# Transformer layer: two FFNs around an MLA and differential-attention mixer

A Trainium2 kernel in Tile, and a series of changes to it. Each change is traced through the code, then its result is given.

The kernel runs a gated feed-forward block, a mixer of latent and differential attention with gates, and a second feed-forward block, with layer norms between them. Every fp32 operand of a projection is split into a high and a low float32r part, and `products` accumulates their matmuls in PSUM banks; `Pair.seven` computes part of many projections with seven block products instead of eight, and `plain` or `project` units do the rest. `Plan` strings units into one list per block, `later` and `at` hang smaller jobs on them, and loads and `split` steps run ahead of the products. Most large SBUF tiles share the tag `act` with `SLOTS` = 41 slots, many small ones `tmp` with 6, and PSUM tiles `bank` with 8; intermediate rows are parked in DRAM tiles. The framework derives all semaphores from the traced accesses, so the order of tracing decides what a reader sees, and the slot counts decide whether a tile can be placed.

## The inputs

The reference program's inputs, by name, type and shape:

~~~text
x: float32 [1, 256, 2048]
positions: int32 [1, 256]
ln1_g: float32 [1, 2048]
ln1_b: float32 [1, 2048]
ffn1_w_gate: float32 [1, 2048, 5632]
ffn1_w_up: float32 [1, 2048, 5632]
ffn1_w_down: float32 [1, 5632, 2048]
w_in: float32 [1, 2048, 8256]
mla_q_norm_g: float32 [1, 512]
mla_w_uq: float32 [1, 512, 1536]
mla_kv_norm_g: float32 [1, 512]
mla_w_uk: float32 [1, 512, 1024]
mla_w_uv: float32 [1, 512, 1024]
diff_lambda_q1: float32 [1, 128]
diff_lambda_k1: float32 [1, 128]
diff_lambda_q2: float32 [1, 128]
diff_lambda_k2: float32 [1, 128]
diff_subln_g: float32 [1, 256]
w_branch_mla: float32 [1, 1024, 2048]
w_branch_diff: float32 [1, 1024, 2048]
w_out: float32 [1, 2048, 2048]
ln2_g: float32 [1, 2048]
ln2_b: float32 [1, 2048]
ffn2_w_gate: float32 [1, 2048, 5632]
ffn2_w_up: float32 [1, 2048, 5632]
ffn2_w_down: float32 [1, 5632, 2048]
ln3_g: float32 [1, 2048]
ln3_b: float32 [1, 2048]
~~~

## The kernel

This version passes the check below. Parts that the changes do not touch are left out, as marked.

~~~python
import heapq
import math
from collections import deque
from contextlib import ExitStack
import concourse.bass as bass
import concourse.tile as tile
from concourse import mybir
from concourse.masks import make_identity
from concourse._compat import with_exitstack
F32 = mybir.dt.float32
F32R = mybir.dt.float32r
I32 = mybir.dt.int32
AF = mybir.ActivationFunctionType
ALU = mybir.AluOpType
AX = mybir.AxisListType
P = 128
T = 256
D = 2048
DFF = 5632
KD = D // P
KF = DFF // P
RANK = 512
ROPE = 64
HALF = ROPE // 2
MH = 8
DH = 4
DV = 256
G = 2
SLOTS = 41
LAG = 7
RING = 10
PRIOR = 300
WARM = 16
ALPHA = 2.0 ** 0.25
LN_EPS = 1e-5
RMS_EPS = 1e-6
LAMBDA_INIT = 0.8 - 0.6 * math.exp(-0.0)
MLA_SCALE = 192 ** -0.5
DIFF_SCALE = 128 ** -0.5
SLOPES = [2.0 ** (-2.0 * (h + 1)) for h in range(DH)]
NEG = -3.0e38
MAGIC = 12582912.0
INV_2PI = 0.15915494309189535
HALF_PI = math.pi / 2.0
PI_LO = 3.1415925
# ... lines 46 to 54 left out
def layer_kernel(ctx: ExitStack, tc: tile.TileContext, a: dict, out: bass.AP):
    nc = tc.nc
    V, S, GP, PE = nc.vector, nc.scalar, nc.gpsimd, nc.tensor
    const = ctx.enter_context(tc.tile_pool(name="const", bufs=1))
    wpool = ctx.enter_context(tc.tile_pool(name="wpool", bufs=1))
    apool = ctx.enter_context(tc.tile_pool(name="apool", bufs=1))
    small = ctx.enter_context(tc.tile_pool(name="small", bufs=1))
    psum = ctx.enter_context(tc.tile_pool(name="psum", bufs=1, space=bass.MemoryType.PSUM))
    uid = [0]
    def nm(s):
        uid[0] += 1
        return f"{s}_{uid[0]}"
    def act_tile(shape, dt=F32, name="act"):
        return apool.tile(shape, dt, tag="act", name=nm(name), bufs=SLOTS)
    def tmp_tile(shape, name="tmp", dt=F32):
        return small.tile(shape, dt, tag="tmp", name=nm(name), bufs=6)
    def sm(n, name="sm", dt=F32):
        return small.tile([P, n], dt, tag="sm", name=nm(name), bufs=24)
    def mm_bank(name="mm"):
        return psum.tile([P, 512], F32, tag="bank", name=nm(name), bufs=8)
    def tr_bank(name="tr"):
        return mm_bank(name)
    ident = const.tile([P, P], F32, name="ident")
    make_identity(nc, ident)
    warm = tr_bank()
    mask = const.tile([P, 384], F32, name="mask")
# ... lines 81 to 85 left out
    step = [0]
    def later(n, fn):
        uid[0] += 1
        heapq.heappush(todo, (step[0] + n, uid[0], fn))
    def tick():
        step[0] += 1
        while todo and todo[0][0] <= step[0]:
            heapq.heappop(todo)[2]()
    def flush():
        while todo:
            heapq.heappop(todo)[2]()
# ... lines 97 to 104 left out
        def raw(self, q):
            if q not in self.raws:
                self.raws[q] = act_tile([P, 2, 512], F32, self.name + "raw")
            return self.raws[q]
        def quad(self, q, b):
            if (q, b) not in self.tiles:
                self.tiles[q, b] = act_tile([P, 2, 4, P], F32R, self.name)
            t = self.tiles[q, b]
            return t[:, 0], t[:, 1]
        def put(self, q, b, src, i0=0, n=4):
            hi, lo = self.quad(q, b)
            hi, lo = hi[:, i0:i0 + n, :], lo[:, i0:i0 + n, :]
            if len(src.shape) == 4:
                hi, lo = (v.rearrange("p k (i c) -> p k i c", i=4) for v in (hi, lo))
            split(hi, lo, src)
            self.ready.update((4 * q + i0 + i, b) for i in range(n))
        def at(self, which, k, b):
            assert (k, b) in self.ready, (self.name, k, b)
            return self.tiles[k // 4, b][:, which, k % 4, :]
        def sevens(self, d, blocks=False):
            ra, rc = self.raw(2 * d), self.raw(2 * d + 1)
            at = self.forms.setdefault(d, {})
            st = {}
            def k_first(v):
                return v.rearrange("p (k i c) -> p k i c", k=4, i=4) if blocks else v
            def of_raw(r, b):
                return r[:, b, :].rearrange("p (i k c) -> p k i c", i=4, k=4) if blocks else r[:, b, :]
            def keep(p, hi, lo):
                at[p] = [v.rearrange("p (k t) -> p k t", k=4) for v in (hi, lo)]
            def sums():
                a0, a1, c0, c1 = (of_raw(r, b) for r in (ra, rc) for b in range(2))
                fa = st["a"] = act_tile([P, 2, 512], F32, "fa")
                fb = st["b"] = act_tile([P, 2, 512], F32, "fb")
                f5, f6, f7, f3 = (k_first(f[:, i, :]) for f in (fa, fb) for i in range(2))
                for out, in0, in1 in ((f5, a1, c1), (f7, a1, a0), (f6, a0, f5), (f3, c0, f6)):
                    V.tensor_tensor(out=out, in0=in0, in1=in1, op=ALU.subtract)
            def pair(src, p0, p1):
                hi, lo = (act_tile([P, 2, 512], F32R, "xs") for _ in range(2))
                if src is None and blocks:
                    for b in range(2):
                        split(k_first(hi[:, b, :]), k_first(lo[:, b, :]), of_raw(rc, b))
                else:
                    split(hi, lo, rc if src is None else src)
                for i, p in enumerate((p0, p1)):
                    keep(p, hi[:, i, :], lo[:, i, :])
            def minus():
                t = act_tile([P, 2, 512], F32R, "xs")
                n = tmp_tile([P, 512], "neg")
                S.mul(k_first(n), of_raw(ra, 0), -1.0)
                split(t[:, 0, :], t[:, 1, :], n)
                keep(1, t[:, 0, :], t[:, 1, :])
            return [minus, lambda: pair(None, 2, 4), sums, lambda: pair(st["a"], 5, 6), lambda: pair(st["b"], 7, 3)]
    def split(hi, lo, src):
        S.copy(hi, src)
        V.tensor_tensor(out=lo, in0=src, in1=hi.bitcast(F32), op=ALU.subtract)
# ... lines 160 to 162 left out
    ahead = [0, 0]
    def set_ring(n):
        while len(ring) > n:
            ring.pop(0)
        while len(ring) < n:
            ring.insert(0, [act_tile([P, 1024], F32R, "wring") for _ in range(2)])
    def catch_up(n):
        while len(behind) > n:
            behind.popleft()()
# ... lines 172 to 187 left out
    def look(n_loaded, n_prepared):
        ahead[:] = [n_loaded, n_prepared]
        advance(n_loaded, n_prepared)
# ... lines 191 to 200 left out
    def next_pair():
# ... lines 202 to 205 left out
        return pair
    def products(o, xs, pair, first, last):
        wh, wl = pair
        whole = [(x, wh[:, g, :]) for g, (xh, xl) in enumerate(xs) for x in (xh, xl)]
# ... lines 210 to 212 left out
    def project(w, x, k_tiles, width, done, k0=0, hook=None):
# ... lines 214 to 222 left out
        def one(j):
            st = {}
            def load():
                st["raw"] = wpool.tile([P, G * width], F32, tag="raw", name=nm("raw"), bufs=4)
                nc.sync.dma_start(st["raw"], w[j])
            def prep():
                pair = [t[:, :G * width] for t in next_pair()]
                split(*pair, st["raw"])
                st["pair"] = [t.rearrange("p (g n) -> p g n", g=G) for t in pair]
# ... lines 232 to 236 left out
    PLACES = {"chain": {1: "X", 6: "X", 7: "X", 5: "Z", 2: "Y", 4: "W", 3: "Z", (0, 0): "Y", (0, 1): "W",
# ... lines 238 to 242 left out
    class Plan:
        def __init__(self):
            self.items, self.before, self.attached, self.made = [], {}, {}, {}
        def at(self, i, fn, inline=False):
            assert i >= 0, i
            (self.before if inline else self.attached).setdefault(i, []).append(fn)
        def ahead_of(self, i, fn):
            self.made.setdefault(i, []).append(fn)
        def run(self):
# ... lines 252 to 257 left out
    def one_lag():
        lag[0] = 0
        catch_up(0)
        set_ring(6)
        look(3, 4)
    class Pair:
        def __init__(self, x, ws, kind, widths=(512, 512)):
            self.x, self.w, self.kind, self.widths = x, ws, kind, widths
            self.places = PLACES[kind]
            self.banks = {}
            self.blocks = {}
            self.seen = set()
            self.k0 = 0
        def bank(self, what):
            n = self.places[what]
            first = n not in self.banks
            if first:
                self.banks[n] = mm_bank()
            return self.banks[n], first
        def seven(self, d, p, then=None):
            fresh = {1: ("A", 0, 0), 2: ("E", 0, 2), 3: ("D", 1, 2)}
            src = {1: "A", 5: "A", 6: "A", 4: "A", 2: "E", 3: "D", 7: "D"}[p]
            joins = {6: "D", 4: "E"}
            adds = {1: "A", 6: "D"}
            def one(s):
                st = {}
                def load():
                    n, n0, o = fresh[p]
                    t = self.blocks[n, s] = act_tile([P, 1024], F32, "sraw")
                    nc.sync.dma_start(t, self.w[n0][4 * d + o + s])
                def prep():
                    t = self.blocks[src, s]
                    if p in joins:
                        V.tensor_tensor(out=t, in0=t, in1=self.blocks[joins[p], s], op=ALU.add)
                    pair = next_pair()
                    split(*pair, t)
                    st["pair"] = [v.rearrange("p (g n) -> p g n", g=G) for v in pair]
                    if p in adds:
                        nc.gpsimd.dma_start(self.blocks[adds[p], s], self.w[1][4 * d + s], accum_op=ALU.add)
                def now():
                    o, first = self.bank(p)
                    xh, xl = self.x.forms[d][p]
                    products(o, [(xh[:, 2 * s + g], xl[:, 2 * s + g]) for g in range(G)], st["pair"], first, s == 1)
                    if s == 1 and then is not None:
                        then()
                unit(load if p in fresh else None, prep, now)
            return [lambda s=s: one(s) for s in range(2)]
        def plain(self, n, j, then=None, apart=False):
            return [lambda: self.plain_unit(n, j, then, apart)]
        def plain_unit(self, n, j, then, apart):
            st = {}
            width = self.widths[n]
            def load():
                st["raw"] = wpool.tile([P, G * width], F32, tag="raw", name=nm("raw"), bufs=4)
                nc.sync.dma_start(st["raw"], self.w[n][j])
            def prep():
                pair = [v[:, :G * width] for v in next_pair()]
                split(*pair, st["raw"])
                st["pair"] = [v.rearrange("p (g n) -> p g n", g=G) for v in pair]
            def half(b):
                o, first = self.bank((n, b))
                ks = [self.k0 + 2 * j + g for g in range(G)]
                products(o[:, :width], [(self.x.at(0, k, b), self.x.at(1, k, b)) for k in ks], st["pair"], first, True)
                if then is not None:
                    then(b)
            if apart:
                unit(load, prep, lambda: half(0), lambda: half(1))
            else:
                unit(load, prep, lambda: (half(0), half(1)))
    def snapshots():
        ts = [act_tile([P, 2, 512], F32, "snap") for _ in range(2)]
        return [t[:, i, :] for t in ts for i in range(2)]
    ORDER = (1, 2, None, 5, None, 3, 6, None, 4, 7, None)
    EVEN = (1, None, 2, None, 3, None, 5, None, (6, 0), None, (6, 1), None, 4, None, 7)
    def weave(order, sevens, plains):
        plains = list(plains)
        sparse = len(plains) < order.count(None)
        r, seen = [], 0
        for i in order:
            if i is None:
                seen += 1
                if not sparse or seen % 2 == 0:
                    r.append(plains.pop(0))
            elif isinstance(i, int):
                r += sevens[i]
            else:
                r.append(sevens[i[0]][i[1]])
        return r + plains
    def group(x, w0, w1, done):
        pr = Pair(x, (w0, w1), "chain")
        bk = pr.banks
        end = KD // G
        st = {}
        def snap(i, n):
            def f():
                if "t" not in st:
                    st["t"] = snapshots()
                S.copy(st["t"][i], bk[n])
            return f
        def last0(b):
            done(0, b, bk["YW"[b]], st["t"][2 * b], ALU.subtract)
        def last1(b):
            if b == 0:
                done(1, 0, bk["Z"], st["t"][1], ALU.add)
            else:
                done(1, 1, bk["X"], st["t"][3], ALU.add)
        thens = {1: snap(0, "X"), 6: snap(1, "X"), 7: snap(2, "X"), 5: snap(3, "Z")}
        sevens = {p: pr.seven(0, p, thens.get(p)) for p in range(1, 8)}
        plains = [f for n, last in enumerate((last0, last1)) for j in range(4, end)
                  for f in pr.plain(n, j, last if j == end - 1 else None)]
        return weave(ORDER, sevens, plains)
    def opening(x, ws, done, widths=(512, 512)):
        pr = Pair(x, ws, "open", widths)
        end = KD // G
        def last(n):
            return lambda b: done(n, b, pr.banks[("YW", "ZV", "XQ")[n][b]])
        return [f for q in range(KD // 4) for n in range(len(ws)) for j in (2 * q, 2 * q + 1)
                for f in pr.plain(n, j, last(n) if j == end - 1 else None, True)]
    def rows_to_quad(src, b, x, q, gain=None, shift=None):
        t = tr_bank()
        for i in range(4):
            PE.transpose(t[:, i * P:(i + 1) * P], src[:, i * P:(i + 1) * P], ident)
        if gain is not None:
            full = x.raw(q)[:, b, :] if q in x.kept else tmp_tile([P, 512], "full")
            for i in range(4):
                k = 4 * q + i
# ... lines 384 to 387 left out
    def rstd(v, eps, n, between=None):
# ... lines 389 to 393 left out
        V.tensor_scalar(out=w, in0=v, scalar1=eps, scalar2=-4.0, op0=ALU.add, op1=ALU.mult)
        if between is not None:
            between()
        y = sm(n, "y")
        V.reciprocal(y, sd)
        t = sm(n, "t")
        if n == 1:
            V.scalar_tensor_tensor(out=t, in0=y, scalar=w, in1=y, op0=ALU.mult, op1=ALU.mult)
        else:
            y2 = sm(n, "y2")
            V.tensor_tensor(out=y2, in0=y, in1=y, op=ALU.mult)
# ... lines 405 to 407 left out
        return f
    def halves(residual, prior, gap, got, done=None, raw=False):
        rows = {}
        def row(i, h):
            t = rows[i, h] = act_tile([P, 1024], F32, "gb")
            nc.gpsimd.dma_start(t, prior[i][0:1, h * 1024:(h + 1) * 1024].partition_broadcast(P))
            later(6, lambda: S.mul(t, t, ALPHA))
        def fetch(b, h):
            t = act_tile([P, 1024], F32, "z")
            nc.gpsimd.dma_start(t, residual[b, :, h * 1024:(h + 1) * 1024])
            got(b, h, t)
            if raw:
                later(8, lambda: S.mul(t, t, ALPHA))
            if prior is None:
                return
            for i, op in ((0, ALU.mult), (1, ALU.add)):
                later(7 + i, lambda i=i, op=op: V.tensor_tensor(out=t, in0=t, in1=rows[i, h], op=op))
            if done is not None:
                later(9, lambda: done(b, h, t))
        n = 0
        for h in range(2):
            jobs = [] if prior is None else [lambda i=i, h=h: row(i, h) for i in range(2)]
            for f in jobs + [lambda b=b, h=h: fetch(b, h) for b in range(2)]:
                later(n, f)
                n += gap
    def polish(res, prior):
        def back(b, h, t):
            nc.gpsimd.dma_start(res[b, :, h * 1024:(h + 1) * 1024], t)
        halves(res, prior, 12, lambda b, h, t: None, back)
    class LayerNorm:
        def __init__(self, scale, residual, last, each, x=None, cols=None, prior=None, raw=False):
# ... lines 439 to 441 left out
            if cols is not None:
                self.cols = [small.tile([P, KD], F32, tag="cols", name=nm("cols"), bufs=4) for _ in range(2)]
# ... lines 444 to 446 left out
            self.z = [[None, None], [None, None]]
            def got(b, h, t):
                self.z[b][h] = t
            halves(residual, prior, 8 if prior is None else 3, got, raw=raw)
            self.rows = last
            self.gb = None
            self.stats = [small.tile([P, 4, 6], F32, tag="bn", name=nm("bn"), bufs=4) for _ in range(2)]
        def take_row(self, i, h):
            if self.gb is None:
                self.gb = [[None, None], [None, None]]
            t = self.gb[i][h] = act_tile([P, 1024], F32, "gb")
            nc.gpsimd.dma_start(t, self.rows[i][0:1, h * 1024:(h + 1) * 1024].partition_broadcast(P))
        def at(self, c, b):
            return self.z[b][c // 2][:, (c % 2) * 512:(c % 2) * 512 + 512]
        def join(self, c, b, src, sign):
            z = self.at(c, b)
            V.scalar_tensor_tensor(out=z, in0=src, scalar=sign * self.scale, in1=z, op0=ALU.mult, op1=ALU.add)
        def evac(self, c, b, bank):
            z = self.at(c, b)
            with tc.high_priority(offset=PRIOR):
# ... lines 467 to 474 left out
                if c == 3:
                    self.normalise(b)
            if c == 3 and self.cols is not None:
                self.turn(b)
        def normalise(self, b):
            mv = sm(2, "mv")
            V.bn_aggr(mv, self.stats[b].rearrange("p a s -> p (a s)"))
            zs = [self.at(c, b) for c in range(4)]
            if self.cols is None:
                gs, bs = ([self.gb[i][c // 2][:, (c % 2) * 512:(c % 2) * 512 + 512] for c in range(4)] for i in range(2))
                def center(c):
                    V.scalar_tensor_tensor(out=zs[c], in0=zs[c], scalar=mv[:, 0:1], in1=gs[c],
                                           op0=ALU.subtract, op1=ALU.mult)
                r = rstd(mv[:, 1:2], LN_EPS, 1, lambda: center(0))
                for c in range(4):
# ... lines 490 to 496 left out
            for c in range(4):
                V.tensor_scalar(out=zs[c], in0=zs[c], scalar1=mv[:, 0:1], scalar2=r,
                                op0=ALU.subtract, op1=ALU.mult)
                self.each(b, c, zs[c])
        def turn(self, b):
            def one(c):
                rows_to_quad(self.at(c, b), b, self.x, c, *self.cols)
            if b == 0:
# ... lines 505 to 507 left out
                lag[0] = 0
            else:
                for c in range(4):
                    later(4 + c, lambda c=c: one(c))
                lag[0] = LAG
    def ffn(n, x, wgu, wdn, residual, rows, each, first=None, nxt=None, cols=None, prior=None):
        hb = {}
        hT = dram.tile([KF // 4, 2, P, 512], F32, name=f"hT{n}")
# ... lines 516 to 521 left out
        def half(c, b, up, gate):
# ... lines 523 to 529 left out
            if c % 2 == 1:
                later(2, lambda: put_h(b, q))
        def gu_done(c, b, bank):
            half(c, b, bank[:, 256:512], bank[:, 0:256])
        def sum_done(c, b, bank, snap, op):
            t = tmp_tile([P, 512], "gus")
            V.tensor_tensor(out=t, in0=bank, in1=snap, op=op)
            half(c, b, t[:, 256:512], t[:, 0:256])
        plan = Plan()
        items, at, ahead_of = plan.items, plan.at, plan.ahead_of
        items += opening(x, (wgu[0], wgu[1]), gu_done)
        for p in range(1, KF // 4):
            items += group(x, wgu[2 * p], wgu[2 * p + 1],
                           lambda n_, b, bank, snap, op, p=p: sum_done(2 * p + n_, b, bank, snap, op))
        for i, f in enumerate(x.sevens(0)):
            (ahead_of if first is not None else at)(i + 10, f)
        if first is not None:
            first(at, ahead_of)
        if prior is not None:
            at(KD + 22, lambda: polish(residual, prior))
        at(16, one_lag)
        hx = [Acts("h") for _ in range(2)]
        st = {}
        def get(i, q):
            nc.scalar.dma_start(hx[i].raw(q), hT[q].rearrange("b p f -> p b f"))
        def put(i, q, b):
            hx[i].put(q, b, hx[i].raw(q)[:, b, :].rearrange("p (i k c) -> p k i c", i=4, k=4))
        def take(i, q):
            at(len(items) - 16, lambda: get(i, q))
            for b in range(2):
                at(len(items) - 4 + b, lambda b=b: put(i, q, b))
        for i, (c0, c1) in enumerate(((0, 1), (2, 3))):
            pr = Pair(hx[i], (wdn[c0], wdn[c1]), "stream")
            bk = pr.banks
            sums = {}
            def gather(p, i=i, c0=c0, c1=c1, bk=bk, sums=sums):
                ln = st["ln"]
                if p == 1:
                    sums["t"] = snapshots()
                s1, s2, s3, q5 = sums["t"]
                def more(n, out, bank, src, c, b, sign):
                    def f():
                        if bank is not None:
                            V.tensor_tensor(out=out, in0=bk[bank], in1=src, op=ALU.add)
                        ln.join(c, b, out, sign)
                    later(n, f)
                if p == 1:
                    S.copy(s1, bk["U1"])
                    more(1, s1, None, None, c0, 0, -1.0)
                if p == 6:
                    V.tensor_tensor(out=s2, in0=bk["U6"], in1=s1, op=ALU.add)
                if p == 7:
                    more(1, s3, "U7", s2, c0, 1, -1.0)
                    more(3, s2, "Q", s2, c1, 0, 1.0)
                    more(5, s3, "Q", s3, c1, 1, 1.0)
            def ends(n, i=i, c0=c0, c1=c1, bk=bk):
                names = (("Y", "W"), ("Z", "V"))[n]
                return lambda b: st["ln"].evac((c0, c1)[n], b, bk[names[b]])
            def lone(q, ns=(0, 0, 1, 1), apart=False, i=i, pr=pr):
                if (q, 0) not in pr.seen:
                    pr.seen.add((q, 0))
                    take(i, q)
                js = {0: [2 * q, 2 * q + 1], 1: [2 * q, 2 * q + 1]}
                r = []
                for n in ns:
                    j = js[n].pop(0)
                    r += pr.plain(n, j, ends(n) if j == KF // G - 1 else None, apart)
                return r
            def seven(d, qs, last, i=i, pr=pr, gather=gather):
                t = len(items)
                at(t - 18, lambda: get(i, 2 * d))
                at(t - 16, lambda: get(i, 2 * d + 1))
                for k, f in enumerate(hx_forms(i, d)):
                    at(t - 7 + k, f)
                for m, q in enumerate(qs):
                    at(t - 12 + 12 * m, lambda q=q: get(i, q))
                    for b in range(2):
                        at(t - 1 + b + 11 * m, lambda q=q, b=b: put(i, q, b))
                plains = [f for q in qs for n in range(2) for g in range(2) for f in pr.plain(n, 2 * q + g)]
                sevens = {p: pr.seven(d, p, (lambda p=p: gather(p)) if last else None) for p in range(1, 8)}
                return weave(EVEN, sevens, plains)
            def hx_forms(i, d):
                box = []
                def step(k):
                    if not box:
                        box.extend(hx[i].sevens(d, True))
                    box[k]()
                return [lambda k=k: step(k) for k in range(5)]
            if i == 0:
                at(len(items) + 2, lambda: st.update(ln=LayerNorm(0.5, residual, rows, each, nxt, cols, None, prior is None)))
            items += lone(4)
            items += seven(0, (5, 6), False)
            items += lone(7)
            if i == 0:
# ... lines 624 to 628 left out
                items += lone(10)
            else:
                items += seven(1, (8,), True)
                if rows is not None:
                    for k in range(4):
                        at(len(items) - 6 + 2 * k, lambda k=k: st["ln"].take_row(k % 2, k // 2))
# ... lines 635 to 639 left out
    def at_unit(u, fn):
        def hook(j):
            if j == u:
                fn()
        return hook
    def widen():
        look(3, 2)
        set_ring(RING)
        lag[0] = LAG
    bias = [const.tile([P, 384], F32, name=f"bias{h}") for h in range(DH)]
    sincos = const.tile([P, 2, 2, HALF], F32, name="sincos")
    lam = const.tile([P, 1], F32, name="lam")
    subg = const.tile([P, DV], F32, name="subg")
# ... lines 653 to 712 left out
    def rope(dst1, dst2, src, b, heads):
        v = src.rearrange("p (h j i) -> p h j i", h=heads, j=2)
        n = heads * ROPE
        tc_ = tmp_tile([P, heads, 2, HALF], "ropec")
        ts_ = tmp_tile([P, heads, 2, HALF], "ropes")
        sin = sincos[:, b, 0, :].unsqueeze(1).unsqueeze(1).to_broadcast([P, heads, 2, HALF])
        cos = sincos[:, b, 1, :].unsqueeze(1).unsqueeze(1).to_broadcast([P, heads, 2, HALF])
        V.tensor_tensor(out=tc_, in0=v, in1=cos, op=ALU.mult)
        V.tensor_tensor(out=ts_, in0=v, in1=sin, op=ALU.mult)
        V.tensor_tensor(out=dst1, in0=tc_[:, :, 0, :], in1=ts_[:, :, 1, :], op=ALU.subtract)
        V.tensor_tensor(out=dst2, in0=ts_[:, :, 0, :], in1=tc_[:, :, 1, :], op=ALU.add)
    def to_cols(row, dst, b, n):
        t = tr_bank()
        for i in range(n):
            PE.transpose(t[:, i * P:(i + 1) * P], row[:, i * P:(i + 1) * P], ident)
        S.copy(dst[:, 0:n, b * P:(b + 1) * P], t[:, :n * P].rearrange("p (i t) -> p i t", i=n))
    def softmax(s, scale, bias_t):
# ... lines 730 to 736 left out
        p = small.tile([P, 384], F32, tag="p", name=nm("p"), bufs=3)
# ... lines 738 to 743 left out
    SEG = ((0, P), (P, 384))
    def p_cols(p):
# ... lines 746 to 748 left out
        pt = small.tile([P, 384], F32, tag="p", name=nm("pt"), bufs=3)
        S.copy(pt, t[:, 0:384])
        return pt
    def mixer(x, norm):
# ... lines 753 to 755 left out
        cn = Acts("cn")
        krT = act_tile([P, 2, T], F32, "krT")
        plan = Plan()
        items, at = plan.items, plan.at
        def c_norm(b, i):
# ... lines 761 to 767 left out
            V.scalar_tensor_tensor(out=c, in0=c, scalar=r, in1=gain[:, i * RANK:(i + 1) * RANK],
                                   op0=ALU.mult, op1=ALU.mult)
            later(4, lambda: rows_to_quad(c, b, cn, i))
        def c_done(n, b, bank):
            lo, hi = ((0, 512), (512, 800), (800, 1024))[n]
            S.copy(c_row[b][:, lo:hi], bank[:, 0:hi - lo])
            if n == 0:
                later(1 + 2 * b, lambda: c_norm(b, 0))
            if n == 2:
                kr_done(b, bank[:, hi - lo:hi - lo + ROPE])
                later(1 + 2 * b, lambda: c_norm(b, 1))
        def kr_done(b, bank):
            kr = tmp_tile([P, T], "kr_row")
            V.memset(kr[:, 64:192], 0.0)
            rope(kr[:, 0:32].unsqueeze(1), kr[:, 32:64].unsqueeze(1), bank, b, 1)
            V.tensor_copy(kr[:, 192:256], kr[:, 0:64])
            later(3, lambda: to_cols(kr, krT, b, 2))
        def parks(n, name):
            return [dram.tile([2, P, 512], F32, name=f"{name}{c}") for c in range(n)]
        def park_cols(t, dst):
            tr = tr_bank()
            for i in range(4):
                PE.transpose(tr[:, i * P:(i + 1) * P], t[:, i * P:(i + 1) * P], ident)
            u = tmp_tile([P, 512], "turned")
            S.copy(u, tr)
            nc.gpsimd.dma_start(dst, u)
        def fetch_cols(park):
            t = act_tile([P, 4, T], F32, "cols4")
            for b in range(2):
                nc.scalar.dma_start(t[:, :, b * P:(b + 1) * P], park[b].rearrange("p (k t) -> p k t", k=4))
            return t
        def fetch_rows(park):
            t = act_tile([P, 2, 512], F32, "rows4")
            nc.scalar.dma_start(t, park.rearrange("b p f -> p b f"))
            return t
        def summed(park, as_cols):
            def done(n, b, bank, snap, op):
                t = tmp_tile([P, 512], "sum")
                V.tensor_tensor(out=t, in0=bank, in1=snap, op=op)
                if as_cols:
                    later(2, lambda: park_cols(t, park[n][b]))
                else:
                    nc.gpsimd.dma_start(park[n][b], t)
            return done
        def short(ws, k0, finish):
            pr = Pair(cn, ws, "open")
            pr.k0 = k0
            def last(n):
                def f(b):
                    finish(n, b, pr.banks[("YW", "ZV")[n][b]])
                return f
            for j in range(2):
                for n in range(2):
                    if ws[n] is not None:
                        items.extend(pr.plain(n, j, last(n) if j == 1 else None))
        def copied(park, as_cols):
            def finish(n, b, bank):
                t = tmp_tile([P, 512], "copy")
                S.copy(t, bank)
                if as_cols:
                    later(2, lambda: park_cols(t, park[n][b]))
                else:
                    nc.gpsimd.dma_start(park[n][b], t)
            return finish
        qp, kp, vp, dqp, dkp, dvp = (parks(2, n) for n in ("q", "k", "v", "dq", "dk", "dv"))
        qrp = parks(1, "qr")[0]
        omp, odp = parks(2, "om"), parks(2, "od")
        gp = [parks(2, f"gate{f}_") for f in range(4)]
        def qr_finish(n, b, bank):
            t = tmp_tile([P, 512], "qr")
            tv = t.rearrange("p (h j i) -> p h j i", h=MH, j=2)
            rope(tv[:, :, 0, :], tv[:, :, 1, :], bank, b, MH)
            later(3, lambda: park_cols(t, qrp[b]))
        items += opening(x, [a[f"wc{n}"][0] for n in range(3)], c_done, (512, 288, 288))
        for i, f in enumerate(x.sevens(0)):
            at(i + 17, f)
        at(len(items), one_lag)
        items += group(x, a["wdq"][0], a["wdq"][1], summed(dqp, True))
        short((a["wuq"][0], a["wuq"][1]), 0, copied(qp, True))
        short((a["wuq"][2], None), 0, qr_finish)
        short((a["wuk"][0], a["wuk"][1]), 4, copied(kp, True))
        short((a["wuv"][0], a["wuv"][1]), 4, copied(vp, False))
        t_mla = len(items)
        items += group(x, a["wdk"][0], a["wdk"][1], summed(dkp, True))
        items += group(x, a["wdv"][0], a["wdv"][1], summed(dvp, False))
        t_diff = len(items)
        for f in range(4):
# ... lines 855 to 858 left out
        def mla_head(h):
            st = {}
            def scores():
                s = tr_bank()
                for b, (lo, hi) in enumerate(SEG):
                    n = hi - lo
                    qT, kT, _ = sets["mla", h // 4]
                    PE.matmul(s[:, lo:hi], qT[:, h % 4, b * P:(b + 1) * P], kT[:, h % 4, 0:n],
                              start=True, stop=False)
                    PE.matmul(s[:, lo:hi], sets["qr"][:, h // 2, b * P:(b + 1) * P], krT[:, h % 2, 0:n],
                              start=False, stop=True)
                p, r = softmax(s, MLA_SCALE, mask)
                for b, (lo, hi) in enumerate(SEG):
                    V.tensor_scalar(out=p[:, lo:hi], in0=p[:, lo:hi], scalar1=r[:, b:b + 1], scalar2=None,
                                    op0=ALU.mult)
                st["p"] = p
            def turn():
                st["pt"] = p_cols(st["p"])
            def values():
                pt = st["pt"]
                o = tr_bank()
                v = [sets["mla", h // 4][2][:, b, (h % 4) * P:(h % 4 + 1) * P] for b in range(2)]
                PE.matmul(o[:, 0:T], v[0], pt[:, 0:T], start=True, stop=False)
                PE.matmul(o[:, P:T], v[1], pt[:, T:384], start=False, stop=True)
                u = tmp_tile([P, T], "omu")
                S.copy(u, o[:, 0:T])
                nc.gpsimd.dma_start(omp[h // 4][:, :, (h % 4) * P:(h % 4 + 1) * P].rearrange("b p t -> p b t"),
                                    u.rearrange("p (b t) -> p b t", b=2))
            return scores, turn, values
        def diff_head(h):
            st = {}
            def scores():
                pr = []
                for m in range(2):
                    s = tr_bank()
                    i = 2 * h + m
                    for b, (lo, hi) in enumerate(SEG):
                        dqT, dkT, _ = sets["diff", i // 4]
                        PE.matmul(s[:, lo:hi], dqT[:, i % 4, b * P:(b + 1) * P],
                                  dkT[:, i % 4, 0:hi - lo], start=True, stop=True)
                    pr.append(softmax(s, DIFF_SCALE, bias[h]))
                (p1, r1), (p2, r2) = pr
                rl = sm(2, "rl")
                V.tensor_scalar(out=rl, in0=r2, scalar1=lam, scalar2=None, op0=ALU.mult)
                for b, (lo, hi) in enumerate(SEG):
                    V.tensor_scalar(out=p2[:, lo:hi], in0=p2[:, lo:hi], scalar1=rl[:, b:b + 1], scalar2=None,
                                    op0=ALU.mult)
                    V.scalar_tensor_tensor(out=p1[:, lo:hi], in0=p1[:, lo:hi], scalar=r1[:, b:b + 1],
                                           in1=p2[:, lo:hi], op0=ALU.mult, op1=ALU.subtract)
                st["p"] = p1
            def turn():
                st["pt"] = p_cols(st["p"])
            def values():
                pt = st["pt"]
                o = tr_bank()
                dvh = [sets["diff", h // 2][2][:, b, (h % 2) * DV:(h % 2 + 1) * DV] for b in range(2)]
                PE.matmul(o[:, 0:DV], pt[:, 0:P], dvh[0], start=True, stop=True)
                PE.matmul(o[:, DV:2 * DV], pt[:, P:T], dvh[0], start=True, stop=False)
                PE.matmul(o[:, DV:2 * DV], pt[:, T:384], dvh[1], start=False, stop=True)
                ss = sm(2, "oss")
                junk = tmp_tile([P, 512], "junk")
                for b in range(2):
                    S.activation(junk[:, b * DV:(b + 1) * DV], o[:, b * DV:(b + 1) * DV], AF.Square,
                                 accum_out=ss[:, b:b + 1])
                ms = sm(2, "oms")
                V.tensor_scalar(out=ms, in0=ss, scalar1=1.0 / DV, scalar2=None, op0=ALU.mult)
                r = rstd(ms, RMS_EPS, 2)
                orow = tmp_tile([P, 512], "orow")
                for b in range(2):
                    V.scalar_tensor_tensor(out=orow[:, b * DV:(b + 1) * DV], in0=o[:, b * DV:(b + 1) * DV],
                                           scalar=r[:, b:b + 1], in1=subg, op0=ALU.mult, op1=ALU.mult)
                st["o"] = orow
            def turn2():
                t = tr_bank()
                for i in range(4):
                    PE.transpose(t[:, i * P:(i + 1) * P], st["o"][:, i * P:(i + 1) * P], ident)
                u = tmp_tile([P, 512], "odu")
                S.copy(u, t)
                nc.gpsimd.dma_start(odp[h // 2][:, :, (h % 2) * 256:(h % 2 + 1) * 256].rearrange("b p t -> p b t"),
                                    u.rearrange("p (b t) -> p b t", b=2))
            return scores, turn, values, turn2
        def take(kind, c):
            q, k, v = (qp, kp, vp) if kind == "mla" else (dqp, dkp, dvp)
            sets[kind, c] = (fetch_cols(q[c]), fetch_cols(k[c]), fetch_rows(v[c]))
        at(t_mla + 7, lambda: sets.update(qr=fetch_cols(qrp)))
        for c in range(2):
            at(t_mla + 8 + 22 * c, lambda c=c: take("mla", c))
            at(t_diff + 10 + 20 * c, lambda c=c: take("diff", c))
        for h in range(MH):
            for i, f in enumerate(mla_head(h)):
                at(t_mla + 18 + 6 * h + (0, 5, 9)[i], f)
        for h in range(DH):
            for i, f in enumerate(diff_head(h)):
                at(t_diff + 24 + 10 * h + (0, 7, 11, 16)[i], f)
        def back(x_, park, q, i):
            st = {}
            at(i, lambda: st.update(t=fetch_rows(park[q])))
            for b in range(2):
                at(i + 8 + b, lambda b=b: x_.put(q, b, st["t"][:, b, :].rearrange("p (k t) -> p k t", k=4)))
        end = len(items)
        back(om, omp, 0, end - 44)
        back(om, omp, 1, end - 37)
        back(od, odp, 0, end - 28)
        back(od, odp, 1, end - 12)
        gates = {}
        def gate(f):
            for i in range(2):
                gate_half(f, i)
        def gate_half(f, i):
            gates[f, i] = fetch_rows(gp[f][i])
        at(end - 16, lambda: gate_half(0, 0), True)
        at(end - 8, lambda: gate_half(0, 1), True)
        plan.run()
        yq = Acts("y")
        def branch(f):
            g0, g1 = gates[f, 0], gates[f, 1]
            def done0(b, bank):
                V.tensor_tensor(out=g0[:, b, :], in0=bank, in1=g0[:, b, :], op=ALU.mult)
            def done1(b, bank):
                V.tensor_tensor(out=g1[:, b, :], in0=bank, in1=g1[:, b, :], op=ALU.mult)
                V.tensor_tensor(out=g0[:, b, :], in0=g0[:, b, :], in1=g1[:, b, :], op=ALU.add)
                later(5, lambda: rows_to_quad(g0[:, b, :], b, yq, f))
            def open_gates():
                for t in (g0, g1):
                    S.activation(t, t, AF.Sigmoid)
            project(a["wbm"][f], om, MH, 512, done0, hook=at_unit(2, lambda: making.append(open_gates)))
            project(a["wbd"][f], od, MH, 512, done1)
        for f in range(4):
            if f < 3:
                gate(f + 1)
            if f == 1:
                ln = norm()
            branch(f)
        return yq, ln
    dram = ctx.enter_context(tc.tile_pool(name="dram", bufs=1, space=bass.MemoryType.DRAM))
    res = [dram.tile([2, P, D], F32, name=f"res{i}") for i in range(2)]
    xq = Acts("x", (0, 1))
    def first(at, ahead_of):
        for i, q, b in ((0, 0, 0), (1, 0, 1), (3, 1, 0), (4, 1, 1), (6, 2, 0), (7, 2, 1), (9, 3, 0), (10, 3, 1)):
            raw = xq.raw(q)[:, b, :]
            at(i, lambda raw=raw, q=q, b=b: nc.sync.dma_start(raw, a["xT"][q, b]), True)
            ahead_of(4 * q + b, lambda raw=raw, q=q, b=b: xq.put(q, b, raw.rearrange("p (k t) -> p k t", k=4)))
    set_ring(RING)
    look(3, 4)
    lag[0] = 1
    def keep(i):
        def each(b, c, z):
            nc.gpsimd.dma_start(res[i][b, :, c * 512:(c + 1) * 512], z)
        return each
    h1 = Acts("h1", (0, 1))
    ffn(1, xq, a["gu1"], a["dn1"], a["x"], None, keep(0), first, h1, (a["ln1_gc"], a["ln1_bc"]))
    h2 = Acts("h2", (0, 1))
    yq, ln = mixer(h1, lambda: LayerNorm(1.0, res[0], None, keep(1), h2, (a["ln2_gc"], a["ln2_bc"]),
                                         (a["ln1_g"], a["ln1_b"])))
    for c in range(4):
        project(a["w_out"][c], yq, KD, 512, lambda b, bank, c=c: ln.evac(c, b, bank),
                hook=at_unit(0, widen) if c == 3 else None)
    ffn(2, h2, a["gu2"], a["dn2"], res[1], (a["ln3_g"], a["ln3_b"]),
        lambda b, c, z: nc.sync.dma_start(out[b * P:(b + 1) * P, c * 512:(c + 1) * 512], z),
# ... lines 1018 to 1021 left out
def _chunks(w, width):
    k, n = w.shape
    return w.reshape(k // (G * P), G, P, n // width, width).transpose(3, 0, 2, 1, 4).reshape(
        n // width, k // (G * P), P, G * width)
# ... lines 1026 to 1068 left out
def _build(arrays):
# ... lines 1070 to 1072 left out
    aps = {k: nc.dram_tensor(f"in_{k}_dram", v.shape, mybir.dt.from_np(v.dtype), kind="ExternalInput").ap()
           for k, v in arrays.items()}
    out = nc.dram_tensor("out_0_dram", (T, D), F32, kind="ExternalOutput").ap()
# ... lines 1076 to 1085 left out
~~~

## The check

Each version is built for the chip and then run in the instruction-level simulator with its race detector on. The run must end, and the outputs must be finite and agree with the reference within bounds. A version can fail by a data race (a PSUM bank conflict among them), a semaphore race, a deadlock, NaN or inf, wrong values, a read of memory that it has not written, or a refusal by the build. The simulator fills memory that was never written with NaN and refuses most reads of bytes that still belong to an earlier tile. Tile gives a tile its slot at its first write; tiles of one tag take their slots in the order in which the code first writes them, while other ready work may be reordered; a deadlock over slots is found when the kernel is built.

## Change 1, to the kernel above

This one passes the check and is taken as given; a later change starts from it.

~~~diff
--- before.py
+++ after.py
@@ -327,7 +327,7 @@
     def snapshots():
         ts = [act_tile([P, 2, 512], F32, "snap") for _ in range(2)]
         return [t[:, i, :] for t in ts for i in range(2)]
-    ORDER = (1, 2, None, 5, None, 3, 6, None, 4, 7, None)
+    ORDER = (1, None, 2, None, 5, 3, 6, None, 4, None, 7)
     EVEN = (1, None, 2, None, 3, None, 5, None, (6, 0), None, (6, 1), None, 4, None, 7)
     def weave(order, sevens, plains):
         plains = list(plains)
@@ -354,16 +354,18 @@
                     st["t"] = snapshots()
                 S.copy(st["t"][i], bk[n])
             return f
-        def last0(b):
-            done(0, b, bk["YW"[b]], st["t"][2 * b], ALU.subtract)
+        def first_chunk():
+            snap(2, "X")()
+            for b in range(2):
+                done(0, b, bk["YW"[b]], st["t"][2 * b], ALU.subtract)
         def last1(b):
             if b == 0:
                 done(1, 0, bk["Z"], st["t"][1], ALU.add)
             else:
                 done(1, 1, bk["X"], st["t"][3], ALU.add)
-        thens = {1: snap(0, "X"), 6: snap(1, "X"), 7: snap(2, "X"), 5: snap(3, "Z")}
+        thens = {1: snap(0, "X"), 6: snap(1, "X"), 7: first_chunk, 5: snap(3, "Z")}
         sevens = {p: pr.seven(0, p, thens.get(p)) for p in range(1, 8)}
-        plains = [f for n, last in enumerate((last0, last1)) for j in range(4, end)
+        plains = [f for n, last in enumerate((None, last1)) for j in range(4, end)
                   for f in pr.plain(n, j, last if j == end - 1 else None)]
         return weave(ORDER, sevens, plains)
     def opening(x, ws, done, widths=(512, 512)):
@@ -600,7 +602,7 @@
                 at(t - 18, lambda: get(i, 2 * d))
                 at(t - 16, lambda: get(i, 2 * d + 1))
                 for k, f in enumerate(hx_forms(i, d)):
-                    at(t - 7 + k, f)
+                    at(t + (-5, -3, 0, 6, 3)[k], f)
                 for m, q in enumerate(qs):
                     at(t - 12 + 12 * m, lambda q=q: get(i, q))
                     for b in range(2):
@@ -781,7 +783,7 @@
             V.memset(kr[:, 64:192], 0.0)
             rope(kr[:, 0:32].unsqueeze(1), kr[:, 32:64].unsqueeze(1), bank, b, 1)
             V.tensor_copy(kr[:, 192:256], kr[:, 0:64])
-            later(3, lambda: to_cols(kr, krT, b, 2))
+            later(5, lambda: to_cols(kr, krT, b, 2))
         def parks(n, name):
             return [dram.tile([2, P, 512], F32, name=f"{name}{c}") for c in range(n)]
         def park_cols(t, dst):
@@ -937,19 +939,21 @@
                 nc.gpsimd.dma_start(odp[h // 2][:, :, (h % 2) * 256:(h % 2 + 1) * 256].rearrange("b p t -> p b t"),
                                     u.rearrange("p (b t) -> p b t", b=2))
             return scores, turn, values, turn2
-        def take(kind, c):
-            q, k, v = (qp, kp, vp) if kind == "mla" else (dqp, dkp, dvp)
-            sets[kind, c] = (fetch_cols(q[c]), fetch_cols(k[c]), fetch_rows(v[c]))
+        def take(kind, c, i):
+            got = sets[kind, c] = []
+            parks_of = (qp, kp, vp) if kind == "mla" else (dqp, dkp, dvp)
+            for n, (f, p) in enumerate(zip((fetch_cols, fetch_cols, fetch_rows), parks_of)):
+                at(i + 2 * n, lambda f=f, p=p: got.append(f(p[c])))
         at(t_mla + 7, lambda: sets.update(qr=fetch_cols(qrp)))
         for c in range(2):
-            at(t_mla + 8 + 22 * c, lambda c=c: take("mla", c))
-            at(t_diff + 10 + 20 * c, lambda c=c: take("diff", c))
+            take("mla", c, t_mla + 8 + 22 * c)
+            take("diff", c, t_diff + 10 + 20 * c)
         for h in range(MH):
             for i, f in enumerate(mla_head(h)):
                 at(t_mla + 18 + 6 * h + (0, 5, 9)[i], f)
         for h in range(DH):
             for i, f in enumerate(diff_head(h)):
-                at(t_diff + 24 + 10 * h + (0, 7, 11, 16)[i], f)
+                at(t_diff + 24 + 10 * h + (0, 7, 12, 18)[i], f)
         def back(x_, park, q, i):
             st = {}
             at(i, lambda: st.update(t=fetch_rows(park[q])))
~~~

## Change 2, on top of change 1

~~~diff
--- before.py
+++ after.py
@@ -327,7 +327,7 @@
     def snapshots():
         ts = [act_tile([P, 2, 512], F32, "snap") for _ in range(2)]
         return [t[:, i, :] for t in ts for i in range(2)]
-    ORDER = (1, None, 2, None, 5, 3, 6, None, 4, None, 7)
+    ORDER = (1, 2, None, 5, None, 3, 6, None, 4, 7, None)
     EVEN = (1, None, 2, None, 3, None, 5, None, (6, 0), None, (6, 1), None, 4, None, 7)
     def weave(order, sevens, plains):
         plains = list(plains)
@@ -354,18 +354,16 @@
                     st["t"] = snapshots()
                 S.copy(st["t"][i], bk[n])
             return f
-        def first_chunk():
-            snap(2, "X")()
-            for b in range(2):
-                done(0, b, bk["YW"[b]], st["t"][2 * b], ALU.subtract)
+        def last0(b):
+            done(0, b, bk["YW"[b]], st["t"][2 * b], ALU.subtract)
         def last1(b):
             if b == 0:
                 done(1, 0, bk["Z"], st["t"][1], ALU.add)
             else:
                 done(1, 1, bk["X"], st["t"][3], ALU.add)
-        thens = {1: snap(0, "X"), 6: snap(1, "X"), 7: first_chunk, 5: snap(3, "Z")}
+        thens = {1: snap(0, "X"), 6: snap(1, "X"), 7: snap(2, "X"), 5: snap(3, "Z")}
         sevens = {p: pr.seven(0, p, thens.get(p)) for p in range(1, 8)}
-        plains = [f for n, last in enumerate((None, last1)) for j in range(4, end)
+        plains = [f for n, last in enumerate((last0, last1)) for j in range(4, end)
                   for f in pr.plain(n, j, last if j == end - 1 else None)]
         return weave(ORDER, sevens, plains)
     def opening(x, ws, done, widths=(512, 512)):
@@ -953,7 +951,7 @@
                 at(t_mla + 18 + 6 * h + (0, 5, 9)[i], f)
         for h in range(DH):
             for i, f in enumerate(diff_head(h)):
-                at(t_diff + 24 + 10 * h + (0, 7, 12, 18)[i], f)
+                at(t_diff + 24 + 10 * h + (0, 7, 11, 16)[i], f)
         def back(x_, park, q, i):
             st = {}
             at(i, lambda: st.update(t=fetch_rows(park[q])))
~~~

The change restores the earlier `ORDER`, ends a group's first chunk in `last0` on its last plain unit, and moves the diff heads' `values` and `turn2` back to offsets 11 and 16. Two things are to be checked: whether `last0` runs after seven 7's snapshot and every product into `Y` and `W`, and whether `orow` reaches `turn2` without a wait cycle over the `tmp` slots.

`end` is 8, so the chunk-0 plains are `j` = 4 to 7 and `last0` hangs on `j` = 7, the fourth plain. `ORDER` has four `None`, the fourth after `7`, and `weave` fills them in order. Sevens 1, 6 and 7 accumulate in `X`, and the snapshot at 7 fills `st["t"][2]` in the second unit of 7. The PSUM page of the Trainium skill allows such a synchronised read inside an accumulation. Sevens 2 and 4 stand earlier too. `half(b)` traces its `products` before `then(b)`, so `last0(0)` reads a finished `Y`, and `last0(1)` a finished `W` with `st["t"][2]` written.

`values` writes `orow` at offset 11, `turn2` reads it at 16, and the next head's `values` comes at 21, so one `orow` is live. `junk` has no reader. Around it stand two `sum` tiles of `last0` or `last1` and one `odu`, each ended by its DMA: five of six slots even if all are held. The four transposes of `turn2` need `orow`, `ident` and a bank; the group holds four of eight. The `tmp` tile `u` is claimed after them, so no circle closes.

Verdict: it passes the check.

Result: the version passed the check.

## Change 3, to the kernel above

~~~diff
--- before.py
+++ after.py
@@ -600,7 +600,7 @@
                 at(t - 18, lambda: get(i, 2 * d))
                 at(t - 16, lambda: get(i, 2 * d + 1))
                 for k, f in enumerate(hx_forms(i, d)):
-                    at(t - 7 + k, f)
+                    at(t + (-5, -3, 0, 6, 3)[k], f)
                 for m, q in enumerate(qs):
                     at(t - 12 + 12 * m, lambda q=q: get(i, q))
                     for b in range(2):
@@ -781,7 +781,7 @@
             V.memset(kr[:, 64:192], 0.0)
             rope(kr[:, 0:32].unsqueeze(1), kr[:, 32:64].unsqueeze(1), bank, b, 1)
             V.tensor_copy(kr[:, 192:256], kr[:, 0:64])
-            later(3, lambda: to_cols(kr, krT, b, 2))
+            later(5, lambda: to_cols(kr, krT, b, 2))
         def parks(n, name):
             return [dram.tile([2, P, 512], F32, name=f"{name}{c}") for c in range(n)]
         def park_cols(t, dst):
@@ -949,7 +949,7 @@
                 at(t_mla + 18 + 6 * h + (0, 5, 9)[i], f)
         for h in range(DH):
             for i, f in enumerate(diff_head(h)):
-                at(t_diff + 24 + 10 * h + (0, 7, 11, 16)[i], f)
+                at(t_diff + 24 + 10 * h + (0, 7, 12, 18)[i], f)
         def back(x_, park, q, i):
             st = {}
             at(i, lambda: st.update(t=fetch_rows(park[q])))
~~~

The change spreads the `hx_forms` steps from five before to six after a seven's start, delays `to_cols` by two steps, and moves the diff heads' `values` and `turn2` to offsets 12 and 18. Two things are to be checked: whether each `forms[d][p]` is recorded before its product, and whether `act` tiles claimed before `values` can get slots while `sets["diff", c]` is still held.

The steps run `minus` at `t - 5`, `pair(None, 2, 4)` at `t - 3`, `sums` at `t`, `pair(st["b"], 7, 3)` at `t + 3` and `pair(st["a"], 5, 6)` at `t + 6`. For `qs` = (5, 6) there are eight plains for seven `None`, so `EVEN` starts seven 1 at `t`, 2 at `t + 3`, 3 at `t + 6`, 5 at `t + 9`, 6 at `t + 12`, 4 at `t + 16`, 7 at `t + 19`. For (8,) four plains are sparse: 2 starts at `t + 2`, 3 at `t + 5`, 5 at `t + 7`. Each form is recorded before its product, form 5 with one unit to spare, and `sums` precedes both pairs that use its results.

`values` reads only the set's `rows4` tile; `scores`, at offset 0, is the last reader of both `cols4`. One `act` slot is therefore held one unit longer. At `t_diff + 46` stand six ring pairs (12), four quads, seven form tiles, six blocks, two snapshots, that `rows4`, the next set's three and, if each gate is one group, the `rows4` of `back(om, omp, 0, end - 44)`: 36 of 41. `values` claims a bank, `tmp` and `sm` tiles and no `act` tile, so its slot is freed without one.

Verdict: it passes the check.

Result: the version passed the check.

## Change 4, on top of change 2

~~~diff
--- before.py
+++ after.py
@@ -600,7 +600,7 @@
                 at(t - 18, lambda: get(i, 2 * d))
                 at(t - 16, lambda: get(i, 2 * d + 1))
                 for k, f in enumerate(hx_forms(i, d)):
-                    at(t + (-5, -3, 0, 6, 3)[k], f)
+                    at(t - 7 + k, f)
                 for m, q in enumerate(qs):
                     at(t - 12 + 12 * m, lambda q=q: get(i, q))
                     for b in range(2):
@@ -781,7 +781,7 @@
             V.memset(kr[:, 64:192], 0.0)
             rope(kr[:, 0:32].unsqueeze(1), kr[:, 32:64].unsqueeze(1), bank, b, 1)
             V.tensor_copy(kr[:, 192:256], kr[:, 0:64])
-            later(5, lambda: to_cols(kr, krT, b, 2))
+            later(3, lambda: to_cols(kr, krT, b, 2))
         def parks(n, name):
             return [dram.tile([2, P, 512], F32, name=f"{name}{c}") for c in range(n)]
         def park_cols(t, dst):
~~~

The change moves the `hx_forms` steps back to five consecutive units ending three before a seven's start, and runs `to_cols` three steps after `kr_done` instead of five. Two things are to be checked: whether the `act` slots can hold the tiles of `Acts.sevens` claimed that early, and whether `to_cols` can take its bank and release `kr` without waiting on later `tmp` or `bank` tiles.

`sevens` claims one tile in `minus`, two in each of three `pair` calls, and `fa`, `fb`: nine. `lone(4)` has four units, so the first seven's `t - 7` is three items before the last gate/up group ends. There `ORDER` has placed all sevens with five plain units after them, so the form tiles of `x` have no reader left. Held are six ring pairs (12), four quads of `x`, two snapshots, raws 0 and 1, two quads of `q` 4, two raws of `q` 4 and 5, four blocks, and the nine: 37 of 41. For `seven(1, (8,), True)` they are at most 12, four `z`, two raws, the last pair of `d` 0 (2), nine, six blocks, four quads (`q` 6 and 7) and a raw: 40.

`kr_done` for both `b` claims two each of `kr`, `ropec` and `ropes`, exactly the six `tmp` slots. The opening's banks `Y W Z V X Q` are six of eight, and the six are read by `S.copy` and `rope` traced earlier, so `to_cols` finds a bank. Two `PE.transpose` are the last readers of `kr`; they touch no `tmp` tile but `kr`, and the copy into `krT` frees the bank.

Verdict: it passes the check.

Result: the version passed the check.
